# Attention softmax scheduling: distance mask partly moved to TensorE, row-sum inversion split into stages, and a new hand-off from branch C to the first vb projection

A Trainium2 kernel in raw Bass for eight cores, reviewed for correctness before it was run.

## The reference

~~~python
import math
import jax, jax.numpy as jnp
from jax import lax
import numpy as np
D_MODEL = 2048
BATCH = 4
SEQ = 4096
DEPTH = 1
MEM_LEN = 256
EPS = 1e-6
HEAD_DIM_A = 128
WIDTH_A = (3 * D_MODEL) // 4
N_Q_HEADS_A = WIDTH_A // HEAD_DIM_A
N_KV_HEADS_A = N_Q_HEADS_A // 3
KV_WIDTH_A = N_KV_HEADS_A * HEAD_DIM_A
WINDOW = 128
BLOCK = 128
WIDTH_B = (3 * D_MODEL) // 4
CHUNK = 128
GROUP_DIM_B = 128
N_GROUPS_B = WIDTH_B // GROUP_DIM_B
N_HEADS_C = 4
WIDTH_C = D_MODEL // 2
HEAD_DIM_C = WIDTH_C // N_HEADS_C
N_BRANCH = 3
IN_SPLITS = [WIDTH_A, KV_WIDTH_A, KV_WIDTH_A, WIDTH_A,
             WIDTH_B, WIDTH_B, WIDTH_B,
             WIDTH_C, WIDTH_C,
             N_BRANCH * D_MODEL]
N_IN = sum(IN_SPLITS)
NEG_INF = -1e30
kernel_name = "hybrid_gated_window_gmlp_memxattn"
def rmsnorm(x, gain):
    xf = x.astype(jnp.float32)
    xf = xf * lax.rsqrt(jnp.mean(xf * xf, axis=-1, keepdims=True) + EPS)
    return (xf * gain.astype(jnp.float32)).astype(x.dtype)
def layernorm(x, gain, bias):
    xf = x.astype(jnp.float32)
    mu = jnp.mean(xf, axis=-1, keepdims=True)
    xc = xf - mu
    var = jnp.mean(xc * xc, axis=-1, keepdims=True)
    y = xc * lax.rsqrt(var + EPS) * gain.astype(jnp.float32) + bias.astype(jnp.float32)
    return y.astype(x.dtype)
def alibi_slopes(n):
    def pow2_slopes(m):
        start = 2.0 ** (-8.0 / m)
        return [start ** (i + 1) for i in range(m)]
    if math.log2(n).is_integer():
        s = pow2_slopes(n)
    else:
        c = 2 ** int(math.floor(math.log2(n)))
        s = pow2_slopes(c) + pow2_slopes(2 * c)[0::2][: n - c]
    return np.asarray(s, dtype=np.float32)
def windowed_gqa_sink(q, k, v, sink):
    B, S, Hq, Dh = q.shape
    Hkv = k.shape[2]
    rep = Hq // Hkv
    nb = S // BLOCK
    qb = q.reshape(B, nb, BLOCK, Hkv, rep, Dh)
    pad = ((0, 0), (BLOCK, BLOCK), (0, 0), (0, 0))
    kp = jnp.pad(k, pad).reshape(B, nb + 2, BLOCK, Hkv, Dh)
    vp = jnp.pad(v, pad).reshape(B, nb + 2, BLOCK, Hkv, Dh)
    kb = jnp.concatenate([kp[:, :-2], kp[:, 1:-1], kp[:, 2:]], axis=2)
    vb = jnp.concatenate([vp[:, :-2], vp[:, 1:-1], vp[:, 2:]], axis=2)
    scale = 1.0 / math.sqrt(Dh)
    scores = jnp.einsum('bnqhrd,bnkhd->bnhrqk', qb, kb).astype(jnp.float32) * scale
    t = jnp.arange(BLOCK)[:, None]
    j = jnp.arange(3 * BLOCK)[None, :]
    dist = jnp.abs(t - (j - BLOCK))
    key_pos = (jnp.arange(nb)[:, None] - 1) * BLOCK + jnp.arange(3 * BLOCK)[None, :]
    valid = (dist <= WINDOW)[None] & ((key_pos >= 0) & (key_pos < S))[:, None, :]
    slopes = jnp.asarray(alibi_slopes(Hq)).reshape(Hkv, rep)
    alibi = -slopes[:, :, None, None] * dist.astype(jnp.float32)[None, None]
    scores = scores + alibi[None, None]
    scores = jnp.where(valid[None, :, None, None], scores, NEG_INF)
    sink_col = jnp.broadcast_to(sink.astype(jnp.float32).reshape(1, 1, Hkv, rep, 1, 1),
                                scores.shape[:-1] + (1,))
    probs = jax.nn.softmax(jnp.concatenate([scores, sink_col], axis=-1), axis=-1)[..., :-1]
    out = jnp.einsum('bnhrqk,bnkhd->bnqhrd', probs.astype(v.dtype), vb)
    return out.reshape(B, S, Hq * Dh)
def chunked_spatial_gating(u, v, ln_gain, ln_bias, w_s, b_s):
    B, S, _ = u.shape
    u = jax.nn.gelu(u, approximate=False)
    v = layernorm(jax.nn.gelu(v, approximate=False), ln_gain, ln_bias)
    vc = v.reshape(B, S // CHUNK, CHUNK, N_GROUPS_B, GROUP_DIM_B)
    s = jnp.einsum('gts,bcsgd->bctgd', w_s, vc) + b_s.T[None, None, :, :, None]
    return u * s.reshape(B, S, WIDTH_B)
def memory_cross_attention(q, mem_h, w_kv_mem):
    B, S, _ = q.shape
    M = mem_h.shape[1]
    kv = mem_h @ w_kv_mem
    k, v = jnp.split(kv, 2, axis=-1)
    qh = q.reshape(B, S, N_HEADS_C, HEAD_DIM_C)
    kh = k.reshape(B, M, N_HEADS_C, HEAD_DIM_C)
    vh = v.reshape(B, M, N_HEADS_C, HEAD_DIM_C)
    scores = jnp.einsum('bshd,bmhd->bhsm', qh, kh).astype(jnp.float32) / math.sqrt(HEAD_DIM_C)
    probs = jax.nn.softmax(scores, axis=-1).astype(vh.dtype)
    out = jnp.einsum('bhsm,bmhd->bshd', probs, vh)
    return out.reshape(B, S, WIDTH_C)
def setup_inputs(seed: int = 0) -> dict:
    key = jax.random.key(seed)
    ks = jax.random.split(key, 20)
    f = jnp.float32
    nrm = lambda k, shape, scale: jax.random.normal(k, shape, f) * scale
    return {
        "x": nrm(ks[0], (BATCH, SEQ, D_MODEL), 1.0),
        "mem": nrm(ks[1], (BATCH, MEM_LEN, D_MODEL), 1.0),
        "norm_gain": 1.0 + nrm(ks[2], (DEPTH, D_MODEL), 0.02),
        "mem_norm_gain": 1.0 + nrm(ks[3], (DEPTH, D_MODEL), 0.02),
        "w_in": nrm(ks[4], (DEPTH, D_MODEL, N_IN), D_MODEL ** -0.5),
        "sink": nrm(ks[5], (DEPTH, N_Q_HEADS_A), 0.5),
        "ln_v_gain": 1.0 + nrm(ks[6], (DEPTH, WIDTH_B), 0.02),
        "ln_v_bias": nrm(ks[7], (DEPTH, WIDTH_B), 0.01),
        "w_spatial": nrm(ks[8], (DEPTH, N_GROUPS_B, CHUNK, CHUNK), CHUNK ** -0.5),
        "b_spatial": 1.0 + nrm(ks[9], (DEPTH, N_GROUPS_B, CHUNK), 0.01),
        "w_kv_mem": nrm(ks[10], (DEPTH, D_MODEL, 2 * WIDTH_C), D_MODEL ** -0.5),
        "w_br_a": nrm(ks[11], (DEPTH, WIDTH_A, D_MODEL), WIDTH_A ** -0.5),
        "w_br_b": nrm(ks[12], (DEPTH, WIDTH_B, D_MODEL), WIDTH_B ** -0.5),
        "w_br_c": nrm(ks[13], (DEPTH, WIDTH_C, D_MODEL), WIDTH_C ** -0.5),
        "w_out": nrm(ks[14], (DEPTH, D_MODEL, D_MODEL), D_MODEL ** -0.5),
        "final_gain": 1.0 + nrm(ks[15], (D_MODEL,), 0.02),
    }
def reference(x, mem, norm_gain, mem_norm_gain, w_in, sink, ln_v_gain, ln_v_bias,
              w_spatial, b_spatial, w_kv_mem, w_br_a, w_br_b, w_br_c, w_out, final_gain):
    B, S, D = x.shape
    split_idx = [int(c) for c in np.cumsum(IN_SPLITS)[:-1]]
    for l in range(DEPTH):
        h = rmsnorm(x, norm_gain[l])
        proj = h @ w_in[l]
        (q_a, k_a, v_a, z_a, u_b, v_b, z_b, q_c, z_c, gates) = jnp.split(proj, split_idx, axis=-1)
        o_a = windowed_gqa_sink(q_a.reshape(B, S, N_Q_HEADS_A, HEAD_DIM_A),
                                k_a.reshape(B, S, N_KV_HEADS_A, HEAD_DIM_A),
                                v_a.reshape(B, S, N_KV_HEADS_A, HEAD_DIM_A),
                                sink[l])
        o_a = o_a * jax.nn.silu(z_a)
        o_b = chunked_spatial_gating(u_b, v_b, ln_v_gain[l], ln_v_bias[l], w_spatial[l], b_spatial[l])
        o_b = o_b * jax.nn.silu(z_b)
        mem_h = rmsnorm(mem, mem_norm_gain[l])
        o_c = memory_cross_attention(q_c, mem_h, w_kv_mem[l]) * jax.nn.silu(z_c)
        g_a, g_b, g_c = jnp.split(jax.nn.sigmoid(gates), N_BRANCH, axis=-1)
        merged = (o_a @ w_br_a[l]) * g_a + (o_b @ w_br_b[l]) * g_b + (o_c @ w_br_c[l]) * g_c
        x = x + merged @ w_out[l]
    return rmsnorm(x, final_gain)
~~~

## The kernel before

This version passed the check below.

Parts that the change does not touch are left out, as marked.

~~~python
import math
from contextlib import ExitStack
import numpy as np
import ml_dtypes
import concourse.bass as bass
import concourse.mybir as mybir
from concourse.bass_utils import run_bass_kernel_spmd
F32 = mybir.dt.float32
BF16 = mybir.dt.bfloat16
AF = mybir.ActivationFunctionType
ALU = mybir.AluOpType
AX = mybir.AxisListType
D = 2048
NCORES = 8
EPS = 1e-6
SCALE_A = 1.0 / math.sqrt(128.0)
SCALE_C = 1.0 / math.sqrt(256.0)
BIGNEG = -1.0e6
C_Q, C_K, C_V, C_ZA = 0, 1536, 2048, 2560
C_UB, C_VB, C_ZB = 4096, 5632, 7168
C_QC, C_ZC, C_G = 8704, 9728, 10752
NSLOT = 8
ENGS = ["pe", "act", "dve", "pool", "sp"]
# ... lines 24 to 33 left out
class Sched:
    RING = 8
    def __init__(self, nc):
# ... lines 37 to 40 left out
        self.cr = {}
    def op(self, eng, emit, r=(), w=(), dma=False):
        ops = self.ops[eng]
        tok = (eng, len(ops))
# ... lines 45 to 78 left out
        return tok
    def wait_all(self, eng, toks):
        self.ops[eng].append(dict(emit=None, deps=set(toks), dma=False, sig=False, dn=None))
    def finish(self, stack):
# ... lines 83 to 87 left out
        prog = {e: stack.enter_context(nc.semaphore("prog_" + e)) for e in ENGS}
        rings = {}
        for e in ENGS:
            n = len(self.dmas[e])
            if n:
                rings[e] = [stack.enter_context(nc.semaphore("ring_%s_%d" % (e, i)))
# ... lines 94 to 103 left out
        block = stack.enter_context(nc.Block())
        def run(e):
            def body(h):
                known = {}
# ... lines 108 to 132 left out
def chunk_plan():
# ... lines 134 to 138 left out
    def tile(first):
# ... lines 140 to 143 left out
        for h in range(12):
            p.append(("q", h))
            if first and 1 <= h <= 10:
                p += kv[h - 1]
        p += [("qc", i) for i in range(8)]
# ... lines 149 to 155 left out
        return p
    return tile(True), tile(False)
PLAN0, PLAN1 = chunk_plan()
WALL = list(dict.fromkeys(PLAN0))
ROW = {name: i for i, name in enumerate(WALL)}
STREAM = [(0, n) for n in PLAN0] + [(1, n) for n in PLAN1]
def build_program():
    nc = bass.Bass("TRN2", target_bir_lowering=False)
    def din(name, shape, dt=F32):
        return nc.dram_tensor(name, list(shape), dt, kind="ExternalInput").ap()
    wall = din("wall", [len(WALL) * 128, 2048])
    xs_d = din("xs", [8 * 128, 2048])
    xh_d = din("xh", [4 * 128, 1024])
    xt_d = din("xt", [16 * 128, 1024])
    mt_d = din("mt", [4 * 128, 1024])
    xr_d = din("xr", [2048, D])
    ng_d = din("ng", [128, 16])
    mg_d = din("mg", [128, 16])
    fg_d = din("fg", [1, D])
    sink_d = din("sink", [1, 12])
    lng_d = din("lng", [128, 12])
    lnb_d = din("lnb", [128, 12])
    wsT_d = din("wsT", [128, 1536])
    bs_d = din("bs", [1, 1536])
    nd_d = din("nd", [128, 7 * 128], BF16)
    identf_d = din("identf", [128, 128])
    sel_d = din("sel", [128, 512], BF16)
    low_d = din("low", [128, 1])
    y = nc.dram_tensor("y", [2048, D], F32, kind="ExternalOutput").ap()
    slopes = alibi_slopes(12)
    with ExitStack() as st:
        def sb(name, shape, dt):
            return st.enter_context(nc.sbuf_tensor(name, list(shape), dt))
        hT = sb("hT", [128, 16, 1024], BF16)
        OT = sb("OT", [128, 32768], BF16)
        AR = sb("AR", [128, 16384], BF16)
        KEEPK = sb("KEEPK", [128, 4, 384], BF16)
        KEEPV = sb("KEEPV", [128, 3, 512], BF16)
        HX = sb("HX", [128, 4096], BF16)
        KcT = sb("KcT", [128, 8, 256], BF16)
        Vc = sb("Vc", [128, 2, 1024], BF16)
        RG = sb("RG", [128, NSLOT, 2048], BF16)
        GN = sb("GN", [128, 2048], F32)
        ND = sb("ND", [128, 7 * 128], BF16)
        IDF = sb("IDF", [128, 128], F32)
        ONES = sb("ONES", [128, 128], BF16)
        ONEF = sb("ONEF", [128, 128], F32)
        SEL = sb("SEL", [128, 512], BF16)
        WST = sb("WST", [128, 12, 128], BF16)
        CC = sb("CC", [128, 12, 128], F32)
        SM = sb("SM", [128, 320], F32)
        ps = st.enter_context(nc.psum_tensor("ps", [128, 4096], F32))
        S = Sched(nc)
        BASE = {"AR": AR, "OT": OT, "HX": HX}
        def view(buf, off, cols, dt):
            if buf == "GN":
                return GN[:, off // 4: off // 4 + cols]
# ... lines 213 to 224 left out
        POOLS = {"all": list(range(8)), "proj": [0, 1], "sc": [2, 3, 4], "pv": [5, 6, 7],
                 "bproj": [0, 1, 2, 3, 4], "sp": [5, 6, 7]}
        nxt = {k: 0 for k in POOLS}
        def bank(pool="all"):
            p = POOLS[pool]
            b = p[nxt[pool] % len(p)]
            nxt[pool] += 1
            return b
# ... lines 233 to 270 left out
        def group(pairs, n, pool, evac, sub=4, after=None):
            box = {}
            out = []
            N = len(pairs)
# ... lines 275 to 295 left out
            return out
        def run(lst):
            for f in lst:
                f()
        def weave(main, side):
            n = len(main)
            k = 0
# ... lines 303 to 311 left out
        rr = [0]
        def copy_out(dst, src, w, eng=None):
            if eng is None:
                eng = ("act", "dve")[rr[0] % 2]
# ... lines 316 to 320 left out
            return eng
        def spdma(out, in_, r=(), w=()):
            return S.op("sp", lambda h: h.dma_start(out=out, in_=in_), r=r, w=w, dma=True)
        c_eps = smalloc(1)
# ... lines 325 to 339 left out
        V_OFF, KT_OFF, Q_OFF, E_OFF = 0, 8192, 16384, (20480, 26624)
        Vt = view("AR", V_OFF, 4096, BF16).rearrange("p (b c) -> p b c", c=512)
        kTt = view("AR", KT_OFF, 4096, BF16).rearrange("p (g t) -> p g t", t=1024)
        HTH_OFF = 16384
# ... lines 344 to 359 left out
        class Norm:
# ... lines 361 to 393 left out
            def fold(self, p, pe):
# ... lines 395 to 412 left out
                else:
                    for k in range(2):
                        S.op("dve", lambda h, k=k: h.tensor_tensor(out=ac, in0=ac, in1=sq[:, k * w:(k + 1) * w],
                                                                   op=ALU.add), r=sqc, w=self.acc)
            def total(self):
                w = self.w
                self.b = bank()
                S.op("pe", lambda h: h.matmul(psb(self.b, w), lhsT=ONEF[:], rhs=self.ac, start=True, stop=True),
                     r=["onef"] + self.acc, w=pc(self.b))
            def rstd(self):
                w, rs = self.w, self.rs
                S.op("act", lambda h: h.activation(out=rs, in_=psb(self.b, w), func=AF.Sqrt, scale=1.0 / D,
                                                   bias=smc(c_eps)), r=["eps"], w=self.rsc + pc(self.b))
                hw = w // 2
                for q in range(2):
                    S.op("dve", lambda h, q=q: h.reciprocal(out=rs[:, q * hw:(q + 1) * hw],
                                                            in_=rs[:, q * hw:(q + 1) * hw]), w=self.rsc)
            def scale(self, k0=0, k1=16):
# ... lines 431 to 445 left out
        HM = ["hm%d" % kc for kc in range(16)]
# ... lines 447 to 449 left out
            load_chunk(n)
        nS1.load(gate=["R2"])
        load_chunk(4, gate=nS1.xc(8))
        for n in range(5, NSLOT):
            load_chunk(n)
        S.op("pool", lambda h: h.dma_start(out=WST[:].rearrange("p g t -> p (g t)"), in_=wsT_d[:, :]),
             w=["wst"], dma=True)
        spdma(smc(c_mg, 16), mg_d[:, :], w=["mg"])
        spdma(IDF[:], identf_d[:, :], w=["idf"])
        spdma(SEL[:], sel_d[:, :], w=["sel"])
        spdma(smc(c_low), low_d[:, :], w=["low"])
        spdma(ND[:], nd_d[:, :], w=["nd"])
        spdma(smc(c_lng, 12), lng_d[:, :], w=["lng"])
        spdma(smc(c_lnb, 12), lnb_d[:, :], w=["lnb"])
        spdma(smc(c_sk, 12), sink_d[0:1, :].broadcast_to([128, 12]), w=["sk"])
        spdma(CC[:].rearrange("p g t -> p (g t)"), bs_d[0:1, :].broadcast_to([128, 1536]), w=["cc"])
        warm(130)
        for p in range(4):
            nS0.raw_piece(p, 1)
            nS0.square(p)
            nS0.fold(p, True)
            if p < 3:
                warm(24)
# ... lines 473 to 477 left out
        def kblk(tt, g, lb):
            kp = keep_abs(tt, lb)
            if kp is not None:
                return KEEPK[:, g, kp * 128:(kp + 1) * 128], ["kk%d_%d" % (g, kp)]
            i = lb if tt == 0 else lb - 2
            return kTt[:, g, i * 128:(i + 1) * 128], cel("AR", KT_OFF + g * 2048 + i * 256, 256)
        def vblk(tt, lb):
            kp = keep_abs(tt, lb)
            if kp is not None:
                return KEEPV[:, kp, :], ["kv%d" % kp]
            i = lb if tt == 0 else lb - 2
            return Vt[:, i, :], cel("AR", V_OFF + i * 1024, 1024)
        def k_evac(tt, g, lbs, eng=None):
            def f(b):
                runs = []
                for i, lb in enumerate(lbs):
# ... lines 494 to 500 left out
                    else:
                        runs.append(dict(key=key, i=i, n=1, lb=lb, cl=list(cl)))
                e = eng
                for x in runs:
                    kp = keep_abs(tt, x["lb"])
                    if kp is not None:
                        dst = KEEPK[:, g, kp * 128:(kp + x["n"]) * 128]
                    else:
                        i = x["lb"] if tt == 0 else x["lb"] - 2
                        dst = kTt[:, g, i * 128:(i + x["n"]) * 128]
                    e = copy_out(dst, psb(b, x["n"] * 128, x["i"] * 128), w=x["cl"] + pc(b), eng=e)
            return f
        def k_scaled(g, lb0, nrm):
# ... lines 514 to 523 left out
        def v_group(tt, v, lb, sub=4):
            if tt == 1 or lb <= 8:
                t0 = (lb - 1) * 128
                pr = [(hT[:, kc, t0:t0 + 128], v.mov(kc), [v.cell(kc), hcells((lb - 1) // 4, kc)])
                      for kc in range(16)]
            else:
                i = {9: 0, 17: 1}[lb]
                pr = [(hTh[:, kc, i * 128:(i + 1) * 128], v.mov(kc), [v.cell(kc)] + hthc(kc)) for kc in range(16)]
            dst, dc = vblk(tt, lb)
            return group(pr, 512, "all", lambda b: copy_out(dst, psb(b, 512), w=dc + pc(b), eng="act"), sub=sub)
        def later(fs):
            held = []
            real = S.op
            def defer(eng, emit, r=(), w=(), dma=False):
                if eng == "dve":
                    held.append((eng, emit, r, w, dma))
                    return None
                return real(eng, emit, r, w, dma)
            S.op = defer
            run(fs)
            S.op = real
            return held
        def kv_first():
            ks = [Ck(0, ("k", g)) for g in range(4)]
            def kraw(g):
                return [(ks[g].stat(kc), raw(kc)[0], [ks[g].cell] + raw(kc)[1]) for kc in range(16)]
            for g in range(4):
                kg = group(kraw(g), 512, "all", k_scaled(g, 1, nS0))
                if g < 3:
                    run(kg)
                    nS0.scale(3 * g, min(3 * g + 3, 8))
                else:
                    last = later(kg)
                    nS1.raw_piece(0, 2)
                    for a in last:
                        S.op(*a)
            k1 = []
# ... lines 561 to 570 left out
            v = Mv(0, ("v", 0))
            hold = later([k1[g][3] for g in range(4)])
            for c in ks:
                c.free()
# ... lines 575 to 603 left out
        def kv_stage(tt):
# ... lines 605 to 617 left out
            v.free()
        def prep(step):
            if step == 1:
                for p in range(4):
# ... lines 622 to 645 left out
        def z_stage(tt):
            for (nm, ch0, n) in (("za", 0, 12), ("zb", 12, 12), ("zc", 24, 8)):
                for i in range(n):
                    c = Ck(tt, (nm, i))
                    for s in range(2):
                        dst, dc = ot_slab(ch0 + i, s)
                        run(group(hpair(c, s), 512, "all", lambda b, dst=dst, dc=dc: S.op(
                            "act", lambda h: h.activation(out=dst, in_=psb(b, 512), func=AF.Silu), w=dc + pc(b))))
                    c.free()
                    if tt == 0:
                        prep({4: 1, 6: 2, 8: 3, 10: 4}.get(ch0 + i, 0))
            if tt == 0:
                kv_halo()
                S.op("act", lambda h: h.activation(out=smc(c_es, 12), in_=smc(c_sk, 12), func=AF.Exp),
                     r=["sk"], w=["es"])
        QB0 = [max(1, j - 1) for j in range(10)]
        QB1 = [min(8, j + 1) for j in range(10)]
        NJ = [(QB1[j] - QB0[j] + 1) * 128 for j in range(10)]
        EO = [sum(NJ[:j]) for j in range(10)]
        PACKS = [[[1], [2], [3], [4], [5], [6], [7], [8, 9]], [[0, 1], [2], [3], [4], [5], [6], [7], [8, 9]]]
        def lb_abs(tt, j):
            return 17 if (tt == 1 and j == 9) else j
        def kb(tt, g, j):
            if tt == 1 and j == 9:
                return KEEPK[:, g, 256:384], ["kk%d_2" % g]
            return kblk(tt, g, j)
        def vb_(tt, j):
            if tt == 1 and j == 9:
                return KEEPV[:, 2, :], ["kv2"]
            return vblk(tt, j)
        def a_q(tt, h):
            c = Ck(tt, ("q", h))
            qoff = Q_OFF + (h % 2) * 2048
            qT = view("AR", qoff, 1024, BF16)
            qs = SCALE_A / slopes[h]
            out = []
            for s in range(2):
                out += group(hpair(c, s), 512, "proj", lambda b, s=s: S.op(
                    "act", lambda hh: hh.activation(out=qT[:, s * 512:(s + 1) * 512], in_=psb(b, 512), func=AF.Identity,
                                                    scale=qs), w=cel("AR", qoff + s * 1024, 1024) + pc(b)),
                             after=c.free if s == 1 else None)
            return out
        def a_sc(tt, h):
            g = h // 3
            qoff = Q_OFF + (h % 2) * 2048
            qT = view("AR", qoff, 1024, BF16)
            eoff = E_OFF[h % 2]
            Et = view("AR", eoff, 3072, BF16)
            out = []
            for pi, js in enumerate(PACKS[tt]):
                def f(pi=pi, js=js):
                    b = bank("sc")
                    n = sum(NJ[j] for j in js)
                    nd0 = (5 if len(js) == 1 else 4) * 128 if pi == 0 else 0 if pi == 7 else 256
                    cells = []
                    lst = []
                    o = 0
                    for j in js:
                        kap, kcl = kb(tt, g, j)
                        q0 = (QB0[j] - 1) * 128
                        lst.append((kap, qT[:, q0:q0 + NJ[j]], o, NJ[j]))
                        cells += kcl + cel("AR", qoff + q0 * 2, NJ[j] * 2)
                        o += NJ[j]
                    def emit(hh):
                        ins = None
                        for i, (kap, qap, o_, n_) in enumerate(lst):
                            ins = hh.matmul(psb(b, n_, o_), lhsT=kap, rhs=qap, start=(i == 0), stop=True,
                                            skip_group_check=True)
                        return ins
                    S.op("pe", emit, r=sorted(set(cells)), w=pc(b))
                    S.op("dve", lambda hh: hh.tensor_tensor(out=psb(b, n), in0=psb(b, n), in1=ND[:, nd0:nd0 + n],
                                                            op=ALU.add), r=["nd"], w=pc(b))
                    e0 = EO[js[0]]
                    S.op("act", lambda hh: hh.activation(out=Et[:, e0:e0 + n], in_=psb(b, n), func=AF.Exp,
                                                         scale=slopes[h]), w=cel("AR", eoff + e0 * 2, n * 2) + pc(b))
                out.append(f)
            return out
        nhd = [0]
        class Sums:
            def __init__(self, parts, cells, sink):
                self.parts, self.cells, self.sink = parts, cells, sink
                base = (nhd[0] % 2) * 4096
                nhd[0] += 1
                self.r, self.rc = view("GN", base, 256, F32), cel("GN", base, 1024)
                self.hi = view("GN", base + 1024, 128, F32).bitcast(BF16)
                self.hic = cel("GN", base + 1024, 512)
                self.rl = view("GN", base + 1536, 128, F32).bitcast(BF16)
                self.rlc = cel("GN", base + 1536, 512)
                self.t, self.tc = view("GN", base + 2048, 512, F32), cel("GN", base + 2048, 2048)
                self.b = {}
            def total(self):
                b = bank("pv")
                parts = self.parts
                def emit(hh):
                    ins = None
                    for i in range(max(len(p) for p in parts)):
                        for q in range(4):
                            if i < len(parts[q]):
                                eap, o, n = parts[q][i]
                                ins = hh.matmul(ps[32 * q:32 * q + 32, b * 512 + o:b * 512 + o + n],
                                                lhsT=ONES[:, 0:32], rhs=eap, start=(i == 0), stop=True,
                                                skip_group_check=True)
                    return ins
                S.op("pe", emit, r=sorted(set(self.cells + ["ones"])), w=pc(b))
                r, hi, rl = self.r, self.hi, self.rl
                if self.sink is None:
                    S.op("dve", lambda hh: hh.reciprocal(out=r, in_=psb(b, 256)), w=self.rc + pc(b))
                else:
                    S.op("act", lambda hh: hh.activation(out=r, in_=psb(b, 256), func=AF.Identity,
                                                         bias=smc(self.sink)), r=["es"], w=self.rc + pc(b))
                    S.op("dve", lambda hh: hh.reciprocal(out=r, in_=r), w=self.rc)
                S.op("act", lambda hh: hh.activation(out=hi, in_=r, func=AF.Copy), r=self.rc, w=self.hic)
                S.op("dve", lambda hh: hh.scalar_tensor_tensor(out=rl, in0=hi, scalar=smc(c_low), in1=r, op0=ALU.mult,
                                                               op1=ALU.add), r=self.rc + self.hic + ["low"],
                     w=self.rlc)
            def spread(self, s):
                b = bank("pv")
                self.b[s] = b
                def emit(hh):
                    ins = None
                    for k in range(2):
                        q = 2 * s + k
                        ins = hh.matmul(psb(b, 256, k * 256), lhsT=SEL[:, q * 128:(q + 1) * 128], rhs=self.rl,
                                        start=(k == 0), stop=True, skip_group_check=True)
                    return ins
                S.op("pe", emit, r=["sel"] + self.rlc, w=pc(b))
            def gate(self, s, dst, dstc, b):
                rb, t = self.b[s], self.t
# ... lines 774 to 777 left out
        def a_pv(tt, h):
# ... lines 779 to 786 left out
            for q in range(4):
                lst = []
                for (j, qa, qb) in ((2 * q + 1, 2 * q + 1, 2 * q + 2), (2 * q + 2, 2 * q + 1, 2 * q + 2),
                                    (2 * q, 2 * q + 1, 2 * q + 1), (2 * q + 3, 2 * q + 2, 2 * q + 2)):
                    if tt == 0 and j == 0:
                        continue
                    eap, n, cl = piece(j, qa, qb)
                    lst.append((eap, (qa - 2 * q - 1) * 128, n))
                    qcells += cl
                qparts.append(lst)
            sm = Sums(qparts, qcells, c_es + h)
            def half(s):
                def f():
                    b = bank("pv")
                    parts, cells = [], []
                    for off in (1, 4, 0, 5, 2, 3):
                        j = 4 * s + off
                        if tt == 0 and j == 0:
                            continue
                        qa = max(QB0[j], 4 * s + 1)
# ... lines 807 to 809 left out
                        parts.append((vap[:, g * 128:(g + 1) * 128], eap, (qa - 4 * s - 1) * 128, n))
                        cells += cl + vcl
                    def emit(hh):
                        ins = None
                        for i, (vap, eap, o, n) in enumerate(parts):
                            ins = hh.matmul(psb(b, n, o), lhsT=vap, rhs=eap, start=(i == 0), stop=True,
                                            skip_group_check=True)
                        return ins
                    S.op("pe", emit, r=sorted(set(cells)), w=pc(b))
                    sm.spread(s)
                    oa, oac = ot_slab(h, s)
                    sm.gate(s, oa, oac, b)
                return f
            return [sm.total], [half(0)], [half(1)]
        def c_off(c):
            return ("HX", 0) if c % 2 == 0 else ("AR", Q_OFF)
        def c_q(tt, c):
            buf, off = c_off(c)
            qc = view(buf, off, 2048, BF16)
            out = []
            for dc in range(2):
                ck = Ck(tt, ("qc", 2 * c + dc))
                for s in range(2):
                    o = dc * 1024 + s * 512
                    out += group(hpair(ck, s), 512, "proj", lambda b, o=o: copy_out(
                        qc[:, o:o + 512], psb(b, 512), w=cel(buf, off + o * 2, 1024) + pc(b), eng="act"),
                                 after=ck.free if s == 1 else None)
            return out
        KC_ALL = ["kct%d" % i for i in range(8)]
        VC_ALL = ["vc%d_%d" % (mb, c) for mb in range(2) for c in range(2)]
        def c_sc(tt, c):
            buf, off = c_off(c)
            qc = view(buf, off, 2048, BF16)
# ... lines 843 to 845 left out
            for s in range(2):
                for mb in range(2):
                    def f(s=s, mb=mb):
                        b = bank("sc")
                        def emit(hh):
                            ins = None
# ... lines 852 to 858 left out
                        o = mb * 1024 + s * 512
                        S.op("act", lambda hh: hh.activation(out=Ec[:, o:o + 512], in_=psb(b, 512), func=AF.Exp,
                                                             scale=SCALE_C), w=cel("AR", eoff + o * 2, 1024) + pc(b))
                    out.append(f)
            return out
        def c_pv(tt, c):
            eoff = E_OFF[c % 2]
            Ec = view("AR", eoff, 2048, BF16)
            qparts = [[(Ec[:, mb * 1024 + q * 256:mb * 1024 + (q + 1) * 256], 0, 256) for mb in range(2)]
                      for q in range(4)]
            sm = Sums(qparts, cel("AR", eoff, 4096), None)
            def step(s, dc):
                def f():
                    b = bank("pv")
                    ecl = cel("AR", eoff + s * 1024, 1024) + cel("AR", eoff + 2048 + s * 1024, 1024)
                    def emit(hh):
# ... lines 875 to 877 left out
                                            rhs=Ec[:, mb * 1024 + s * 512:mb * 1024 + (s + 1) * 512],
                                            start=(mb == 0), stop=(mb == 1))
                        return ins
                    S.op("pe", emit, r=VC_ALL + ecl, w=pc(b))
                    if dc == 0:
                        sm.spread(s)
                    oc, occ = ot_slab(24 + c * 2 + dc, s)
                    sm.gate(s, oc, occ, b)
                return f
            return [sm.total], [step(0, 0), step(0, 1)], [step(1, 0), step(1, 1)]
        def kv_mem(i):
            if i < 8:
                c = Ck(0, ("kvk", i))
                return group([(c.stat(kc), hmem[:, kc, :], [c.cell, HM[kc]]) for kc in range(16)], 256, "proj",
                             lambda b: copy_out(KcT[:, i, :], psb(b, 256), w=["kct%d" % i] + pc(b), eng="act"),
                             after=c.free)
            cb = i - 8
            v = Mv(0, ("kvv", cb))
            out = []
            for mb in range(2):
                out += group([(hmem[:, kc, mb * 128:(mb + 1) * 128], v.mov(kc), [v.cell(kc), HM[kc]])
                              for kc in range(16)], 512, "proj",
                             lambda b, mb=mb: copy_out(Vc[:, mb, cb * 512:(cb + 1) * 512], psb(b, 512),
                                                       w=["vc%d_%d" % (mb, cb)] + pc(b), eng="act"),
                             after=v.free if mb == 1 else None)
            return out
        UG_OFF = (24576, 25600)
        T1_OFF = (26624, 28672)
        SQ_OFF = 30720
        gbuf = view("AR", 0, 12288, BF16).rearrange("p (b c) -> p b c", c=1536)
        sqj = view("AR", SQ_OFF, 512, BF16)
        def vb_groups(tt, k):
            v = Mv(tt, ("vb", k))
            out = []
            for tb in range(8):
                def evac(b, tb=tb):
                    gsl = gbuf[:, tb, k * 512:(k + 1) * 512]
                    gcl = cel("AR", tb * 3072 + k * 1024, 1024)
                    col = tb * 3 + k
                    S.op("act", lambda hh: hh.activation(out=gsl, in_=psb(b, 512), func=AF.Gelu,
                                                         accum_out=smc(c_s1 + col)), w=gcl + pc(b) + ["s1_%d" % col])
                    S.op("act", lambda hh: hh.activation(out=sqj, in_=gsl, func=AF.Square,
                                                         accum_out=smc(c_s2 + col)),
                         r=gcl, w=cel("AR", SQ_OFF, 1024) + ["s2_%d" % col])
# ... lines 922 to 1067 left out
        OTF = OT[:].bitcast(F32).rearrange("p (b c) -> p b c", c=2048)
# ... lines 1069 to 1101 left out
        def store(tt, tb, c0, n):
            r0 = tt * 1024 + tb * 128
            out_toks.append(spdma(y[r0:r0 + 128, c0:c0 + n], xo(tb, c0, n), r=xoc(tb, c0, n)))
        def norm_cols(tt, tb, c0, n, cf, sc):
            x_, xc_ = xo(tb, c0, n), xoc(tb, c0, n)
            S.op("dve", lambda hh: hh.scalar_tensor_tensor(
# ... lines 1108 to 1124 left out
        def out_stage(tt):
# ... lines 1126 to 1182 left out
            S.op("dve", lambda hh: hh.tensor_reduce(
                out=smc(cf), in_=smc(c_fq + tb * 4, 3), axis=AX.X, op=ALU.add),
                r=["fq7_%d_0" % q for q in range(3)], w=[sc])
            out_group(w3, tb, 3, 0, 256)
            S.op("dve", lambda hh: hh.tensor_tensor(out=smc(cf), in0=smc(cf), in1=smc(c_fq + tb * 4 + 3), op=ALU.add),
                 r=["fq7_3_0"], w=[sc])
            S.op("dve", lambda hh: hh.tensor_scalar(out=smc(cf), in0=smc(cf), scalar1=1.0 / D, scalar2=EPS,
                                                    op0=ALU.mult, op1=ALU.add), w=[sc])
            out_group(w3, tb, 3, 256, 256)
            S.op("act", lambda hh: hh.activation(out=smc(cf + 1), in_=smc(c_bst), func=AF.Sqrt, scale=1.0 / D,
                                                 bias=smc(cf)), r=["fq7_3_1"], w=[sc])
            S.op("dve", lambda hh: hh.reciprocal(out=smc(cf + 2), in_=smc(cf + 1)), w=[sc])
            for hf in range(2):
                x_, xc_ = xo(tb, hf * 512, 512), xoc(tb, hf * 512, 512)
                S.op("act", lambda hh, x_=x_: hh.activation(out=x_, in_=x_, func=AF.Copy, scale=smc(cf + 2)),
                     r=[sc], w=xc_)
                norm_cols(tt, tb, 1024 + hf * 512, 512, cf, sc)
                store(tt, tb, hf * 512, 512)
        for tt in range(2):
            kv_stage(tt)
            z_stage(tt)
            items = [("a", h) for h in range(12)] + [("c", c) for c in range(4)]
            def side(i, tt=tt):
                sc, pv = [], []
                if 0 <= i - 1 < 16:
                    k, n = items[i - 1]
                    sc = a_sc(tt, n) if k == "a" else c_sc(tt, n)
                if 0 <= i - 2 < 16:
                    k, n = items[i - 2]
                    pv = (a_pv if k == "a" else c_pv)(tt, n)
                if not pv:
                    return sc
                if not sc:
                    return pv
                q = len(sc) // 4
                return pv[0] + sc[:2 * q] + pv[1] + sc[2 * q:3 * q] + pv[2] + sc[3 * q:]
            for i in range(16):
                k, n = items[i]
                main = a_q(tt, n) if k == "a" else c_q(tt, n)
                if tt == 0 and k == "a" and 1 <= n <= 10:
                    main = main + kv_mem(n - 1)
                weave(main, side(i))
            v0 = vb_groups(tt, 0)
            weave(v0[0:8], side(16))
            last = side(17)
            run(last[0])
            run(v0[8:14])
            run(last[1])
            run(v0[14:18])
            run(last[2])
            run(v0[18:])
            for k in range(1, 3):
                run(vb_groups(tt, k))
            ln_stats()
            for g in range(12):
                weave(ub_groups(tt, g), spatial(g - 2) if g >= 2 else [])
            for cc in range(16):
                main = merge_cc(tt, cc, "bproj" if cc == 0 else "all")
                if cc == 0:
                    weave(main[:12], spatial(10) + spatial(11))
                    run(main[12:])
                else:
                    run(main)
                if tt == 0:
                    if cc < 8:
# ... lines 1248 to 1253 left out
            out_stage(tt)
        assert pos[0] == len(STREAM)
        S.wait_all("sp", out_toks)
        S.finish(st)
    return nc
_CACHE = {}
def _consts():
    k = np.arange(128)[:, None].astype(np.float32)
    q = np.arange(128)[None, :].astype(np.float32)
    d_m1 = 128 + k - q
    A = np.where(d_m1 <= 128, -d_m1, BIGNEG).astype(np.float32)
    B = -np.abs(q - k)
    d_p1 = 128 + q - k
    C = np.where(d_p1 <= 128, -d_p1, BIGNEG).astype(np.float32)
    nd = np.concatenate([A, B, A, B, C, B, C], axis=1)
    ident = np.eye(128, dtype=np.float32)
    sel = np.zeros((128, 4, 128), np.float32)
    for i in range(4):
        sel[32 * i:32 * i + 2, i, :] = 1.0
    low = np.where(np.arange(128) % 2 == 1, -1.0, 0.0).astype(np.float32).reshape(128, 1)
    bf = ml_dtypes.bfloat16
    return nd.astype(bf), ident, sel.reshape(128, 512).astype(bf), low
def _stationary(m, c0):
    k = m.shape[0] // 128
    return m[:, c0:c0 + 128].reshape(k, 128, 128).transpose(1, 0, 2).reshape(128, k * 128)
def _moving(m, c0, q):
    return m[q * 512:(q + 1) * 512, c0:c0 + 512].reshape(4, 128, 512).transpose(1, 0, 2).reshape(128, 2048)
def _wall(w_in, w_kv, w_a, w_b, w_c, w_out):
    wall = np.empty((len(WALL), 128, 2048), np.float32)
    col = {"k": C_K, "za": C_ZA, "zb": C_ZB, "zc": C_ZC, "q": C_Q, "qc": C_QC, "ub": C_UB, "ga": C_G,
           "gb": C_G + 2048, "gc": C_G + 4096}
    mov = {"v": (w_in, C_V), "vb": (w_in, C_VB), "out": (w_out, 0), "kvv": (w_kv, 1024)}
    for i, nm in enumerate(WALL):
# ... lines 1287 to 1298 left out
        else:
            wall[i] = _stationary(w_in, col[k] + nm[1] * 128)
    return wall.reshape(-1, 2048)
def _transposed(rows, per):
    t = rows.shape[0]
    return np.ascontiguousarray(rows.T.reshape(16 // per, per, 128, t).transpose(0, 2, 1, 3)).reshape(-1, per * t)
def kernel(x, mem, norm_gain, mem_norm_gain, w_in, sink, ln_v_gain, ln_v_bias, w_spatial, b_spatial,
           w_kv_mem, w_br_a, w_br_b, w_br_c, w_out, final_gain):
# ... lines 1307 to 1309 left out
    B, SEQ, _ = x.shape
    if "nc" not in _CACHE:
        _CACHE["nc"] = build_program()
    nc = _CACHE["nc"]
    wall = _wall(np.asarray(w_in, f32)[0], np.asarray(w_kv_mem, f32)[0], np.asarray(w_br_a, f32)[0],
                 np.asarray(w_br_b, f32)[0], np.asarray(w_br_c, f32)[0], np.asarray(w_out, f32)[0])
    ng = np.ascontiguousarray(np.asarray(norm_gain, f32).reshape(16, 128).T)
    mg = np.ascontiguousarray(np.asarray(mem_norm_gain, f32).reshape(16, 128).T)
    fg = np.asarray(final_gain, f32).reshape(1, D)
    sk = np.asarray(sink, f32).reshape(1, 12)
    lng = np.ascontiguousarray(np.asarray(ln_v_gain, f32).reshape(12, 128).T)
    lnb = np.ascontiguousarray(np.asarray(ln_v_bias, f32).reshape(12, 128).T)
    ws = np.asarray(w_spatial, f32)[0].transpose(2, 0, 1)
    bsp = np.asarray(b_spatial, f32)[0]
    wsT = [np.ascontiguousarray(a.reshape(128, 1536)) for a in (ws, ws[::-1, :, ::-1])]
    bs = [np.ascontiguousarray(a.reshape(1, 1536)) for a in (bsp, bsp[:, ::-1])]
    nd, identf, sel, low = _consts()
    in_maps = []
    for c in range(NCORES):
        b, half = c // 2, c % 2
        xb = x[b]
        if half == 0:
            core, nb = xb[0:2048], xb[2048:2176]
        else:
            core, nb = xb[2048:4096][::-1], xb[1920:2048][::-1]
        halo = np.concatenate([core[1024:1152], nb], axis=0)
        in_maps.append(dict(
            wall=wall,
            xs=np.concatenate([_transposed(core[0:512], 4), _transposed(core[512:1024], 4)], axis=0),
            xh=_transposed(halo, 4), xt=_transposed(core[1024:2048], 1), mt=_transposed(mem[b], 4),
            xr=np.ascontiguousarray(core), ng=ng, mg=mg, fg=fg, sink=sk, lng=lng, lnb=lnb, wsT=wsT[half], bs=bs[half],
            nd=nd, identf=identf, sel=sel, low=low))
    res = run_bass_kernel_spmd(nc, in_maps, core_ids=list(range(NCORES)))
    out = np.empty((B, SEQ, D), f32)
    for c in range(NCORES):
        b, half = c // 2, c % 2
        yc = np.asarray(res.results[c]["y"], f32)
        out[b, half * 2048:(half + 1) * 2048] = yc if half == 0 else yc[::-1]
    return out
~~~

## The change

The change takes load off the Vector engine in windowed attention. For three of the eight score packs per head, the distance mask is placed in PSUM by an identity matmul, and the scores accumulate onto it. The row-sum chain becomes `total`, `invert` and `split`, interleaved with score packs so that no engine waits on a long dependent run. At the end of branch C, the last score exponentials are issued ahead of the first vb group's Gelu evacuation. The two remaining value passes are then woven between vb groups.

~~~diff
--- before.py
+++ after.py
@@ -177,8 +177,9 @@
     lnb_d = din("lnb", [128, 12])
     wsT_d = din("wsT", [128, 1536])
     bs_d = din("bs", [1, 1536])
     nd_d = din("nd", [128, 7 * 128], BF16)
+    ident_d = din("ident", [128, 128], BF16)
     identf_d = din("identf", [128, 128])
     sel_d = din("sel", [128, 512], BF16)
     low_d = din("low", [128, 1])
     y = nc.dram_tensor("y", [2048, D], F32, kind="ExternalOutput").ap()
@@ -199,8 +200,9 @@
         ND = sb("ND", [128, 7 * 128], BF16)
         IDF = sb("IDF", [128, 128], F32)
         ONES = sb("ONES", [128, 128], BF16)
         ONEF = sb("ONEF", [128, 128], F32)
+        IDT = sb("IDT", [128, 128], BF16)
         SEL = sb("SEL", [128, 512], BF16)
         WST = sb("WST", [128, 12, 128], BF16)
         CC = sb("CC", [128, 12, 128], F32)
         SM = sb("SM", [128, 320], F32)
@@ -455,8 +457,9 @@
         S.op("pool", lambda h: h.dma_start(out=WST[:].rearrange("p g t -> p (g t)"), in_=wsT_d[:, :]),
              w=["wst"], dma=True)
         spdma(smc(c_mg, 16), mg_d[:, :], w=["mg"])
         spdma(IDF[:], identf_d[:, :], w=["idf"])
+        spdma(IDT[:], ident_d[:, :], w=["idt"])
         spdma(SEL[:], sel_d[:, :], w=["sel"])
         spdma(smc(c_low), low_d[:, :], w=["low"])
         spdma(ND[:], nd_d[:, :], w=["nd"])
         spdma(smc(c_lng, 12), lng_d[:, :], w=["lng"])
@@ -530,13 +533,13 @@
                 i = {9: 0, 17: 1}[lb]
                 pr = [(hTh[:, kc, i * 128:(i + 1) * 128], v.mov(kc), [v.cell(kc)] + hthc(kc)) for kc in range(16)]
             dst, dc = vblk(tt, lb)
             return group(pr, 512, "all", lambda b: copy_out(dst, psb(b, 512), w=dc + pc(b), eng="act"), sub=sub)
-        def later(fs):
+        def later(fs, who="dve"):
             held = []
             real = S.op
             def defer(eng, emit, r=(), w=(), dma=False):
-                if eng == "dve":
+                if eng == who:
                     held.append((eng, emit, r, w, dma))
                     return None
                 return real(eng, emit, r, w, dma)
             S.op = defer
@@ -684,8 +687,9 @@
                     "act", lambda hh: hh.activation(out=qT[:, s * 512:(s + 1) * 512], in_=psb(b, 512), func=AF.Identity,
                                                     scale=qs), w=cel("AR", qoff + s * 1024, 1024) + pc(b)),
                              after=c.free if s == 1 else None)
             return out
+        PEDIST = (2, 5, 7)
         def a_sc(tt, h):
             g = h // 3
             qoff = Q_OFF + (h % 2) * 2048
             qT = view("AR", qoff, 1024, BF16)
@@ -696,9 +700,9 @@
                 def f(pi=pi, js=js):
                     b = bank("sc")
                     n = sum(NJ[j] for j in js)
                     nd0 = (5 if len(js) == 1 else 4) * 128 if pi == 0 else 0 if pi == 7 else 256
-                    cells = []
+                    cells = ["idt", "nd"] if pi in PEDIST else []
                     lst = []
                     o = 0
                     for j in js:
                         kap, kcl = kb(tt, g, j)
@@ -707,15 +711,18 @@
                         cells += kcl + cel("AR", qoff + q0 * 2, NJ[j] * 2)
                         o += NJ[j]
                     def emit(hh):
                         ins = None
+                        if pi in PEDIST:
+                            hh.matmul(psb(b, n), lhsT=IDT[:], rhs=ND[:, nd0:nd0 + n], start=True, stop=True)
                         for i, (kap, qap, o_, n_) in enumerate(lst):
-                            ins = hh.matmul(psb(b, n_, o_), lhsT=kap, rhs=qap, start=(i == 0), stop=True,
-                                            skip_group_check=True)
+                            ins = hh.matmul(psb(b, n_, o_), lhsT=kap, rhs=qap, start=(i == 0 and pi not in PEDIST),
+                                            stop=True, skip_group_check=True)
                         return ins
                     S.op("pe", emit, r=sorted(set(cells)), w=pc(b))
-                    S.op("dve", lambda hh: hh.tensor_tensor(out=psb(b, n), in0=psb(b, n), in1=ND[:, nd0:nd0 + n],
-                                                            op=ALU.add), r=["nd"], w=pc(b))
+                    if pi not in PEDIST:
+                        S.op("dve", lambda hh: hh.tensor_tensor(out=psb(b, n), in0=psb(b, n), in1=ND[:, nd0:nd0 + n],
+                                                                op=ALU.add), r=["nd"], w=pc(b))
                     e0 = EO[js[0]]
                     S.op("act", lambda hh: hh.activation(out=Et[:, e0:e0 + n], in_=psb(b, n), func=AF.Exp,
                                                          scale=slopes[h]), w=cel("AR", eoff + e0 * 2, n * 2) + pc(b))
                 out.append(f)
@@ -746,16 +753,20 @@
                                                 lhsT=ONES[:, 0:32], rhs=eap, start=(i == 0), stop=True,
                                                 skip_group_check=True)
                     return ins
                 S.op("pe", emit, r=sorted(set(self.cells + ["ones"])), w=pc(b))
-                r, hi, rl = self.r, self.hi, self.rl
+                r = self.r
                 if self.sink is None:
-                    S.op("dve", lambda hh: hh.reciprocal(out=r, in_=psb(b, 256)), w=self.rc + pc(b))
+                    S.op("act", lambda hh: hh.activation(out=r, in_=psb(b, 256), func=AF.Copy), w=self.rc + pc(b))
                 else:
                     S.op("act", lambda hh: hh.activation(out=r, in_=psb(b, 256), func=AF.Identity,
                                                          bias=smc(self.sink)), r=["es"], w=self.rc + pc(b))
-                    S.op("dve", lambda hh: hh.reciprocal(out=r, in_=r), w=self.rc)
+            def invert(self):
+                r, hi = self.r, self.hi
+                S.op("dve", lambda hh: hh.reciprocal(out=r, in_=r), w=self.rc)
                 S.op("act", lambda hh: hh.activation(out=hi, in_=r, func=AF.Copy), r=self.rc, w=self.hic)
+            def split(self):
+                r, hi, rl = self.r, self.hi, self.rl
                 S.op("dve", lambda hh: hh.scalar_tensor_tensor(out=rl, in0=hi, scalar=smc(c_low), in1=r, op0=ALU.mult,
                                                                op1=ALU.add), r=self.rc + self.hic + ["low"],
                      w=self.rlc)
             def spread(self, s):
@@ -819,9 +830,9 @@
                     sm.spread(s)
                     oa, oac = ot_slab(h, s)
                     sm.gate(s, oa, oac, b)
                 return f
-            return [sm.total], [half(0)], [half(1)]
+            return [sm.total, sm.invert, sm.split], [half(0)], [half(1)]
         def c_off(c):
             return ("HX", 0) if c % 2 == 0 else ("AR", Q_OFF)
         def c_q(tt, c):
             buf, off = c_off(c)
@@ -883,9 +894,9 @@
                         sm.spread(s)
                     oc, occ = ot_slab(24 + c * 2 + dc, s)
                     sm.gate(s, oc, occ, b)
                 return f
-            return [sm.total], [step(0, 0), step(0, 1)], [step(1, 0), step(1, 1)]
+            return [sm.total, sm.invert, sm.split], [step(0, 0), step(0, 1)], [step(1, 0), step(1, 1)]
         def kv_mem(i):
             if i < 8:
                 c = Ck(0, ("kvk", i))
                 return group([(c.stat(kc), hmem[:, kc, :], [c.cell, HM[kc]]) for kc in range(16)], 256, "proj",
@@ -1214,23 +1225,31 @@
                     return sc
                 if not sc:
                     return pv
                 q = len(sc) // 4
-                return pv[0] + sc[:2 * q] + pv[1] + sc[2 * q:3 * q] + pv[2] + sc[3 * q:]
+                if k == "a" and len(sc) == 8:
+                    return (sc[:1] + pv[0][:1] + sc[1:2] + pv[0][1:2] + sc[2:3] + pv[0][2:] + sc[3:5] + pv[1] + sc[5:7] +
+                            pv[2] + sc[7:])
+                return pv[0][:1] + sc[:1] + pv[0][1:2] + sc[1:2] + pv[0][2:] + sc[2:3] + pv[1] + sc[3:] + pv[2]
             for i in range(16):
                 k, n = items[i]
                 main = a_q(tt, n) if k == "a" else c_q(tt, n)
                 if tt == 0 and k == "a" and 1 <= n <= 10:
                     main = main + kv_mem(n - 1)
                 weave(main, side(i))
             v0 = vb_groups(tt, 0)
-            weave(v0[0:8], side(16))
-            last = side(17)
-            run(last[0])
-            run(v0[8:14])
-            run(last[1])
-            run(v0[14:18])
-            run(last[2])
+            k, n = items[15]
+            held = later(v0[0:4], "act")
+            run(c_sc(tt, n))
+            for a in held:
+                S.op(*a)
+            p14, p15 = c_pv(tt, 2), c_pv(tt, 3)
+            weave(v0[4:8], p14[0])
+            weave(v0[8:12], p14[1] + p15[0])
+            weave(v0[12:16], p14[2])
+            run(p15[1])
+            run(v0[16:18])
+            run(p15[2])
             run(v0[18:])
             for k in range(1, 3):
                 run(vb_groups(tt, k))
             ln_stats()
@@ -1271,9 +1290,9 @@
     for i in range(4):
         sel[32 * i:32 * i + 2, i, :] = 1.0
     low = np.where(np.arange(128) % 2 == 1, -1.0, 0.0).astype(np.float32).reshape(128, 1)
     bf = ml_dtypes.bfloat16
-    return nd.astype(bf), ident, sel.reshape(128, 512).astype(bf), low
+    return nd.astype(bf), ident.astype(bf), ident, sel.reshape(128, 512).astype(bf), low
 def _stationary(m, c0):
     k = m.shape[0] // 128
     return m[:, c0:c0 + 128].reshape(k, 128, 128).transpose(1, 0, 2).reshape(128, k * 128)
 def _moving(m, c0, q):
@@ -1322,9 +1341,9 @@
     ws = np.asarray(w_spatial, f32)[0].transpose(2, 0, 1)
     bsp = np.asarray(b_spatial, f32)[0]
     wsT = [np.ascontiguousarray(a.reshape(128, 1536)) for a in (ws, ws[::-1, :, ::-1])]
     bs = [np.ascontiguousarray(a.reshape(1, 1536)) for a in (bsp, bsp[:, ::-1])]
-    nd, identf, sel, low = _consts()
+    nd, idb, identf, sel, low = _consts()
     in_maps = []
     for c in range(NCORES):
         b, half = c // 2, c % 2
         xb = x[b]
@@ -1337,9 +1356,9 @@
             wall=wall,
             xs=np.concatenate([_transposed(core[0:512], 4), _transposed(core[512:1024], 4)], axis=0),
             xh=_transposed(halo, 4), xt=_transposed(core[1024:2048], 1), mt=_transposed(mem[b], 4),
             xr=np.ascontiguousarray(core), ng=ng, mg=mg, fg=fg, sink=sk, lng=lng, lnb=lnb, wsT=wsT[half], bs=bs[half],
-            nd=nd, identf=identf, sel=sel, low=low))
+            nd=nd, ident=idb, identf=identf, sel=sel, low=low))
     res = run_bass_kernel_spmd(nc, in_maps, core_ids=list(range(NCORES)))
     out = np.empty((B, SEQ, D), f32)
     for c in range(NCORES):
         b, half = c // 2, c % 2
~~~

## The check

The check is the build for the chip, then a run in the instruction-level simulator with its race detector on. The run must end, and the outputs must be finite and agree with the reference within bounds. The ways it can end:

A. it passes
B. a data race: two accesses to the same memory (SBUF, PSUM or DRAM) that nothing orders, a PSUM bank conflict among them
C. a semaphore race: a wait that different increments can meet, or an increment or clear that is not ordered with a wait and can change what the wait sees
D. deadlock or hang: instructions wait on each other for ever, whether the build finds the cycle, the simulator stops, or the run times out
E. NaN or inf turns up in an output or on the way
F. wrong values: finite, but they differ from the reference by more than the check allows
G. a read of memory that was never written or still holds another tile's data, or an access out of bounds
H. the build refuses the kernel: no space, an operand or instruction that the hardware rules do not allow, or a check of the builder such as low-precision accumulation
I. the chip stops the program with an error

## The review, before the run

**PSUM under the mask matmul.**
- For `pi` in `PEDIST`, the identity matmul writes `psb(b, n)` with `start=True, stop=True`. It clears the bank's written bits and sets them on all n columns.
- Every score matmul then has `start=(i == 0 and pi not in PEDIST)`, which is False, so it adds.
- Pack 2 is `[3]` and pack 5 is `[6]`, each with n = 384 and `nd0 = 256` (blocks A, B, C). Pack 7 is `[8,9]`, 256 + 128 = 384 with `nd0 = 0` (A, B, A). The mask covers every column the scores touch, and 384 fits one bank.
- The identity's group closes at once and the later matmuls carry `skip_group_check=True`. Overlapping accumulation under that flag already exists in `Sums.total`.
- All of these matmuls sit in one PE op with `w=pc(b)`, and the Exp also names `pc(b)`. Dropping the DVE add leaves a direct PE to ACT edge.

**Mask numerics.** Distances up to 128 are exact in bf16. BIGNEG rounds the same way as before because `ND` was already bf16. Identity products are exact, and only the order of the fp32 add changes. The smallest slope, 2^-8, times -1e6 is about -3900, so the exponential is still 0.

**New constant.**
- `IDT` is loaded with `w=["idt"]`, and the PE op reads `"idt"` and `"nd"`.
- `_consts` returns five values, unpacked in order as `nd, idb, identf, sel, low`. The `ident` map entry is bf16, matching `din`.
- The listed SBUF tensors sum to 209152 bytes per partition, 209408 with `IDT`. The Trainium skill's SBUF page gives about 208 KiB usable (212992), so it fits.

**Sums stages.**
- `total` copies the PSUM sums into `r` on ACT in both cases. `invert` takes the reciprocal in place and makes `hi`, and `split` makes `rl`. Each names `rc`, `hic` or `rlc`, so the cross-engine edges remain.
- Every ordering places all three stages before `pv[1]`, the first user of `spread`.

**Side ordering.**
- When `pv` is non-empty, `k` holds the pv item's kind.
- The long form uses sc slices 0, 1, 2, 3:5, 5:7, 7:, which is all eight packs. The other form uses 0, 1, 2, 3:, which is all four.
- At i = 13 (a11 with c0) `len(sc)` is 4, so the second form is taken.

**Deferred ACT ops: the least trusted place.**
- `later(v0[0:4], "act")` records the PE work of the first vb group, then `c_sc`, then the held Gelu and Square. It would break if a PSUM bank were reused before its evacuation is recorded.
- Four pieces per group is supported by `k1[g][3]` being used as the last piece, so v0[0:4] is one group holding one bank.
- `c_sc` draws banks 2, 3, 4. The pool of vb group 0 is not shown. The old code already wove these pieces among `c_sc` steps in both trips, so it must be separate, most plausibly `proj` (0, 1).
- The evacuation lines shown are ACT only, so no unheld consumer runs ahead of them.
- Held ops get their tokens and dependencies at replay, so all dependencies point backwards and no cycle forms.

**AR reuse.**
- c3 exponentials write 26624–30720. The previous user of that region, `c_pv(1)`, was recorded in side(15).
- The tb 0 Gelu writes bytes 0–1023, away from c3's query at 16384–20479. Groups tb 5–7, which reach the Q and E ranges over the three k passes, are recorded after every c_pv step has been recorded. `cel` tracks the rest.

**Tail coverage and pv banks.**
- v0 is taken as 0:4, 4:8, 8:12, 12:16, 16:18, 18:, with nothing lost. All three parts of p14 and of p15 run.
- p14 and p15 take GN bases 0 and 4096, so the overlapped `total` of c3 does not touch c2's `rl` or `t`.
- The rotation is total14 x, step x+1, spread x+2, step x, total15 x+1, step x+2, spread x, step x+1. No spread bank is reassigned before its second gate.

**DMA and semaphores.** One more SP DMA shifts the ring position, which the generic ring code handles. Multi-matmul ops signal on the last instruction, as before.

A 91%, B 1%, C 1%, D 1%, E 1%, F 3%, G 0.5%, H 1%, I 0.5%.

Forecast: A

## The result

The version passed the check. It also gave the right result on a Trainium2 chip.

## Which parts matter

Each of these was run through the same check:

- the change without its part at lines 688 to 717 (from `def a_sc(tt, h):`) of the kernel before: passed the check

## Why

**Mask and scores in one PSUM bank.** For packs 2, 5 and 7 the identity matmul runs first with `start=True, stop=True` over all n columns. The score matmuls follow with `start=(i == 0 and pi not in PEDIST)`, which is False there, so they add. By the Trainium skill's PSUM page, a start flag clears the written bits of the whole bank on the quadrants written, and a matmul without it adds where a bit is set.

The widths agree. Packs `[3]` and `[6]` have 384 columns and read ND from 256, which is blocks A, B, C. Pack `[8, 9]` has 256 + 128 and reads ND from 0, which is A, B, A.

Had the flag stayed `start=(i == 0)`, the first score matmul would have overwritten the mask in its own columns. It would also have cleared the bits of the remaining 128 columns of pack 7, so the second would have overwritten there as well. The result would be finite and wrong, since distances and window limits would vanish (not run).

**Order around that bank.** Identity and scores sit in one PE op with `w=pc(b)`, and the Exp names `pc(b)` too. The two new inputs enter through `["idt", "nd"]`. Without `"nd"` in that list, nothing visible in this op would order the PE read of ND after its DMA, because the DVE add that named it is skipped for these packs.

**Row sums in three stages.** `total`, `invert` and `split` pass data through `self.rc`, `self.hic` and `self.rlc`. Both new return forms of `side` put all of `pv[0]` before `pv[1]`, where the first `spread` reads `self.rl`. If `split` came after `pv[1]`, the spread would use whatever the buffer held before, as a rule the values of two heads earlier.

**Two heads' sums alive at once.** The new tail runs `p14[1] + p15[0]` and only then `p14[2]`. So c3's sums are written while c2's second `spread` still has to read c2's `rl`. This holds because `base = (nhd[0] % 2) * 4096`. Each tile builds 16 Sums, so c2 is the 15th (base 0) and c3 the 16th (base 4096). With a single base, c2's second half would have been scaled by c3's sums.

**Deferred evacuation.** `later(v0[0:4], "act")` records the first vb group's matmuls and holds its Gelu and Square until `c_sc` is recorded. On PE the order is vb group, then scores. On ACT it is the four Exps, then the held ops. The fourth score pack reuses a bank of the three in `"sc"`, and for that bank it waits for an Exp that stands before the held ops. No cycle arises.

A bank shared between that vb group and `"sc"` would have let scores overwrite the sums before the Gelu was recorded.

**AR reuse.** In the first vb pass, the block at tb 6 writes 18432–19455 and tb 7 writes 21504–22527, over c3's query and c2's exponentials. Both come in `run(v0[18:])`, after `p15[2]`.

**What the runs decide.** The full change passed and was right on a chip. The change without the `a_sc` part also passed. So the stages and the new tail hold with the mask on DVE for every pack, and do not depend on the identity matmul.

**Not settled.** The mask part alone, on the old schedule, was not run. The bodies of `Sched.op`, `group` and `weave`, and the pool that vb group 0 draws from, are left out, so their share in the result is inferred. No timing is shown.

## On a chip

The Trainium skill's PSUM page describes two risks on a chip: PSUM bits and data that a previous kernel left behind, and engines meeting in one bank and quadrant. The check's race detector looks for the second as well. In `a_sc` the code opens each score bank with a start flag and names `pc(b)` on every op that touches it, and the chip run shown came out right. Whether the change makes the kernel faster rests on nothing shown.

## The review in hindsight

The forecast was right. A step that it rested on was the PSUM one: "Every score matmul then has `start=(i == 0 and pi not in PEDIST)`, which is False, so it adds", joined to the column count of packs 2, 5 and 7. The check that "p14 and p15 take GN bases 0 and 4096" closed another real danger, two Sums alive at once.

One step was stronger than its ground. Of the vb group's bank pool the review said "so it must be separate", because the old code wove the same pieces among `c_sc` steps. The old pass shows only that no bank clashed in that order. The new order holds the first group's bank across all four score packs, which the old order need not have done, so the old run could not prove it. The passing run shows no harm came of it; the pool itself remains unseen.

## What to carry to other kernels

When an add moves from a vector op into a PSUM accumulation that a start flag opens, check that the flag opens the bank in each quadrant written, that it comes first, that no other start flag falls in that bank and quadrant before the last add onto those columns, and that an earlier matmul, the opening one or one after it, has written every column the later ones are to add to. Carry the removed op's read dependencies over to the op that now reads its inputs. When work is split into stages or deferred, count how many instances of each scratch buffer are now alive together, and check every bank held open against the pools drawn meanwhile.
